# A change to a kernel

A Trainium2 kernel in raw Bass. Each change is traced through the code before it is run; then its result is given, and at the end why.

## The inputs

From the reference program:

~~~python
D_MODEL = 1024
BATCH = 1
SEQ = 512
DEPTH = 2
DEC_BATCH = 1
DEC_SEQ = 64
PAST_LEN = 256
CHUNK = 64
Q_BLOCK = 128
H_A = 8
HD_A = 64
W_A = H_A * HD_A
H_B = 8
HD_B = 64
W_B = H_B * HD_B
H_IDX = 8
D_IDX = 64
MAX_SELECT = 256
N_BUCKETS = 32
MAX_DISTANCE = 128
LN_EPS = 1e-5
ALPHA = (2 * DEPTH) ** 0.25
BETA = (8 * DEPTH) ** -0.25
SB_SCALE = HD_A ** -0.5
ATT_SCALE = HD_B ** -0.5
SPLIT_SIZES = (W_A, W_A, W_A, W_A, W_B, HD_B, HD_B, W_B, H_IDX * D_IDX, D_IDX, H_IDX, D_MODEL, D_MODEL)
D_IN = 4 * W_A + 2 * W_B + 2 * HD_B + H_IDX * D_IDX + D_IDX + H_IDX + 2 * D_MODEL
kernel_name = 'stickbreak_dsa_hybrid_stream_step'
_drawn_inputs = setup_inputs
def setup_inputs(seed: int = 0) -> dict:
    key = jax.random.key(seed)
    ks = jax.random.split(key, 18)
    nrm = jax.random.normal
    f32 = jnp.float32
    col_scale = jnp.concatenate([jnp.full((n,), s, f32) for n, s in zip(
        SPLIT_SIZES, (1.0, 1.0, BETA, 1.0, 1.0, 1.0, BETA, 1.0, 1.0, 1.0, 1.0, 1.0, 1.0))])
    return {
        'x_prompt': nrm(ks[0], (BATCH, SEQ, D_MODEL), f32),
        'x_sample': nrm(ks[1], (DEC_BATCH, DEC_SEQ, D_MODEL), f32),
        'cache_sb_k': nrm(ks[2], (DEPTH, DEC_BATCH, PAST_LEN, H_A, HD_A), f32),
        'cache_sb_v': BETA * nrm(ks[3], (DEPTH, DEC_BATCH, PAST_LEN, H_A, HD_A), f32),
        'cache_dsa_k': nrm(ks[4], (DEPTH, DEC_BATCH, PAST_LEN, HD_B), f32),
        'cache_dsa_v': BETA * nrm(ks[5], (DEPTH, DEC_BATCH, PAST_LEN, HD_B), f32),
        'cache_idx_k': nrm(ks[6], (DEPTH, DEC_BATCH, PAST_LEN, D_IDX), f32),
        'ln_in_g': 1.0 + 0.02 * nrm(ks[7], (D_MODEL,), f32),
        'ln_in_b': 0.02 * nrm(ks[8], (D_MODEL,), f32),
        'w_in': nrm(ks[9], (DEPTH, D_MODEL, D_IN), f32) * (D_MODEL ** -0.5) * col_scale,
        'b_in': 0.02 * nrm(ks[10], (DEPTH, D_IN), f32),
        'w_proj_a': nrm(ks[11], (DEPTH, W_A, D_MODEL), f32) * (W_A ** -0.5),
        'w_proj_b': nrm(ks[12], (DEPTH, W_B, D_MODEL), f32) * (W_B ** -0.5),
        'w_out': nrm(ks[13], (DEPTH, D_MODEL, D_MODEL), f32) * (D_MODEL ** -0.5) * BETA,
        'ln_g': 1.0 + 0.02 * nrm(ks[14], (DEPTH, D_MODEL), f32),
        'ln_b': 0.02 * nrm(ks[15], (DEPTH, D_MODEL), f32),
        'rel_bias': 0.2 * nrm(ks[16], (N_BUCKETS, H_B), f32),
    }
def setup_inputs(seed=0):
    import zlib
    import numpy as np
    out = dict(_drawn_inputs(seed))
    spreads = {}
    factors = {'cache_sb_k': 8.0,
     'cache_sb_v': 8.0,
     'cache_dsa_k': 5.506,
     'cache_dsa_v': 4.447,
     'cache_idx_k': 4.958,
     'ln_in_g': 2.79,
     'ln_in_b': 2.923,
     'w_proj_b': 3.886,
     'rel_bias': 8.0}
    for name, (base, spread) in spreads.items():
        noise = np.random.default_rng([zlib.crc32(name.encode()), seed]).standard_normal(out[name].shape)
        drawn = base * np.exp(spread * noise) if base else spread * noise
        out[name] = __import__('jax').numpy.asarray(drawn.astype(out[name].dtype))
    for name, factor in factors.items():
        out[name] = (out[name] * factor).astype(out[name].dtype)
    return out
~~~

## The kernel

This version passes the check below. Parts that the changes do not touch are left out, as marked.

~~~python
import numpy as np
import concourse.bass as bass
from concourse import mybir
from contextlib import ExitStack
D = 1024
DEPTH = 2
SEQ = 512
DEC = 64
PAST = 256
TOK = DEC + SEQ
KEYS = PAST + TOK
NH = 8
HD = 64
W = NH * HD
# ... lines 15 to 18 left out
SCALE = HD ** -0.5
N_BUCKETS = 32
MAX_DISTANCE = 128
K8 = D // 128
HALF = TOK // 2
PAIRS = NH // 2
# ... lines 25 to 28 left out
SP_CLAMP = 40.0
SEL_PROMPT = min(256, SEQ // 4)
SEL_SAMPLE = min(256, (PAST + DEC) // 4)
REL = 384
# ... lines 33 to 40 left out
UNITS = ([("KI", 0)] + [("QI", m) for m in range(4)] + [("KV", 0)]
# ... lines 42 to 47 left out
CHUNKS = ([("KI", 0, 1), ("QI", 0, 2), ("QI", 1, 2), ("KV", 0, 1)]
# ... lines 49 to 53 left out
FIRST_UNIT = [sum(c[2] for c in CHUNKS[:n]) for n in range(NC + 1)]
# ... lines 55 to 67 left out
    return sum(1 for k, _ in UNITS[:u] if k != "PR")
BIAS_COL = {"QA": 0, "KA": 4, "VA": 8, "GA": 12, "QB": 16, "KV": 20, "GB": 21, "QI": 25, "KI": 29, "RA": 30, "RB": 38}
NBIAS = 46
# ... lines 71 to 74 left out
BT_ORDER = IDX + [("p", 0)]
N_B = len(BT_ORDER) * NH
def tile_of(kind, i):
    if kind == "s":
        return 0, 0, DEC, 0, PAST + DEC, 0, 0
    at = sum(128 * (j + 1) for j in range(i))
    return i + 1, DEC + 128 * i, 128, PAST + DEC, 128 * (i + 1), 320 + at - 128, 320 + at
N_SC = 320 + 256 + 384 + 512
N_MASK = 320 + 128 + 256 + 384 + 512
# ... lines 84 to 91 stand in the diff
    (y_prompt, y_sample, sbk_p, sbv_p, dk_p, dv_p, ik_p, sbk_s, sbv_s, dk_s, dv_s, ik_s) = outs
    scratch = nc.dram_tensor("rel_bias_rows", [128, NH, REL], f32, kind="Internal").ap()
    ctx = ExitStack()
    with ctx:
        def sb(name, shape, dt):
            return ctx.enter_context(nc.sbuf_tensor(name, shape, dt))
        def sem(name):
            return ctx.enter_context(nc.semaphore(name))
        x_nat = sb("x_nat", [128, 5, D], f32)
        xT_hi = sb("xT_hi", [128, K8, TOK], f32r)
        xT_lo = sb("xT_lo", [128, K8, TOK], f32r)
        raw = [sb(f"raw{s}", [128, 2048], f32) for s in range(2)]
        w_hi = [sb(f"w_hi{s}", [128, 1024], f32r) for s in range(2)]
        w_lo = [sb(f"w_lo{s}", [128, 1024], f32r) for s in range(2)]
# ... lines 106 to 112 stand in the diff
        bias = sb("bias", [128, NBIAS], f32)
        bias_q = sb("bias_q", [128, 8], f32)
        ki_nat = sb("ki_nat", [128, 5, HD + NH], f32)
        kv_nat = sb("kv_nat", [128, 7, 128], f32)
        stage = sb("stage", [128, 2, 640], f32)
        top8 = sb("top8", [128, 2, 8], f32)
        neg_max = sb("neg_max", [128, 4], f32)
        row_max = sb("row_max", [128, 4], f32)
        row_sum = sb("row_sum", [128, 4], f32)
        row_inv = sb("row_inv", [128, 4], f32)
        stats = sb("stats", [128, 5, 24], f32)
        mean_var = sb("mean_var", [128, 5, 2], f32)
        std = sb("std", [128, 5], f32)
# ... lines 126 to 138 stand in the diff
            v = attn[:, at:at + n]
            if len(shape) == 2:
                v = v.rearrange("p (a b) -> p a b", a=shape[0])
# ... lines 142 to 154 stand in the diff
        kb2 = view(o_x, 2, KEYS)
        ki2 = view(o_x + 2 * KEYS, 2, KEYS)
        score = view(o_x + 4 * KEYS, N_SC)
        tmp_T = view(o_x + 4 * KEYS + N_SC, 2, TOK)
# ... lines 159 to 174 stand in the diff
        s_const_b = sem("const_cast")
        s_rel = sem("rel_arrived")
        s_relw = sem("rel_widened")
# ... lines 178 to 198 left out
        s_zero = sem("zeros_written")
# ... lines 200 to 222 left out
        s_yb = sem("yb_evacuated")
        s_z = sem("z_done")
        s_min = sem("z_clamped")
# ... lines 226 to 231 stand in the diff
        s_ya = sem("ya_evacuated")
        s_gate = sem("y_gated")
        s_yhi = sem("y_hi_ready")
# ... lines 235 to 252 left out
        s_ka_st = [sem(f"ka_stored{s}") for s in range(2)]
        s_va_st = sem("va_stored")
        block = ctx.enter_context(nc.Block())
        def w_chunk(c, L):
            kind, n, _ = CHUNKS[c]
            slot = raw[c % 2]
# ... lines 259 to 271 left out
        def unit_views(u):
            kind, _ = UNITS[u]
            c = CHUNK_OF[u]
            at = u - FIRST_UNIT[c]
# ... lines 276 to 288 left out
        def y_head(act, L, i):
# ... lines 290 to 292 left out
            nc.scalar.activation(late_y_hi[:, i, :], qy[:, y_row(i), :],
                                 mybir.ActivationFunctionType.Copy).then_inc(s_yhi, 1)
        @block.sync
        def _(sp):
            sp.dma_start(x_nat[0:DEC, 0, :], A["x_sample"][0]).then_inc(s_xin, 16)
# ... lines 298 to 304 stand in the diff
            for L in range(DEPTH):
                for c0, c1, at, n in ((0, C_KB, 0, 128), (C_KB, C_KI, 20, 128), (C_KI, C_RA, 29, HD + NH),
                                      (C_RA, D_IN, 30, 128)):
                    r = L * NBIAS + at
                    sp.dma_start(bias_rows[r:r + (c1 - c0) // n, 0:n],
                                 A["b_in"][L, c0:c1].rearrange("(m p) -> m p", p=n)).then_inc(s_bias, 16)
            for L in range(DEPTH):
                for c in range(NC):
                    sp.wait_ge(s_lo, L * NU + 1 + (FIRST_UNIT[c - 1] if c >= 2 else 0))
                    for dst, src in w_chunk(c, L):
                        sp.dma_start(dst, src).then_inc(s_arr[c % 2], 16)
        @block.tensor
        def _(pe):
            mm = nc.tensor.matmul
# ... lines 319 to 326 left out
            nc.tensor.transpose(ps[:, 0, 0:nb], bias_rows[0:nb, :], ident[0:nb, 0:nb]).then_inc(s_biasT, 1)
            for L in range(DEPTH):
# ... lines 329 to 345 left out
                def dense(u):
                    kind, m = UNITS[u]
                    pe.wait_ge(s_lo, L * NU + u + 2)
                    _, hi, lo = unit_views(u)
# ... lines 350 to 398 left out
                for ti, (kind, i) in enumerate(IDX):
                    tt, t0, n, k0, nk, _, _ = tile_of(kind, i)
# ... lines 401 to 428 left out
                pe.wait_ge(s_zero, L * 6 + 6)
                def logits(s):
                    ti, h = divmod(s, NH)
                    kind, i = BT_ORDER[ti]
                    tt, t0, n, k0, nk, _, mk = tile_of(kind, i)
# ... lines 434 to 437 left out
                def transpose_probs(s):
                    ti, h = divmod(s, NH)
                    _, _, n, _, nk, _, _ = tile_of(*BT_ORDER[ti])
# ... lines 441 to 443 left out
                    for b in range((nk + 127) // 128):
                        kn = min(128, nk - 128 * b)
# ... lines 446 to 448 left out
                def weigh_values(p):
                    ti, m = divmod(p, PAIRS)
                    kind, i = BT_ORDER[ti]
                    _, _, n, _, nk, _, _ = tile_of(kind, i)
# ... lines 453 to 456 left out
                    for b in range(nb):
                        kn = min(128, nk - 128 * b)
                        tile = {0: 5, 1: 6, 2: 0}[b] if kind == "s" else b + 1
                        for hh in range(2):
                            last = mm(ps[64 * hh:64 * hh + 64, 6 + p % 2, 0:n], kv_nat[0:kn, tile, HD:2 * HD],
                                      prob_T[0:kn, (2 * p + hh) % 4, n * b:n * b + n],
                                      start=(b == 0), stop=(b == nb - 1))
                    last.then_inc(s_pv, 1)
                for s in range(N_B + 6):
                    if s < N_B:
                        logits(s)
                    if 3 <= s < N_B + 3:
                        transpose_probs(s - 3)
# ... lines 470 to 554 stand in the diff
                    for half in range(2):
                        u = N_WO + 2 * n + half
                        pe.wait_ge(s_lo, L * NU + u + 2)
                        if n == 0 and half == 0:
                            pe.wait_ge(s_mlo, L * 8 + 8)
                        _, hi, lo = unit_views(u)
                        for t, (t0, nt) in enumerate(TILES):
# ... lines 562 to 572 left out
        def _(act):
            act_f = nc.scalar.activation
            def norm_steps(done):
                for t in range(6):
                    if t < 5:
                        act.wait_ge(s_mv, done + t + 1)
                        act_f(std[:, t:t + 1], mean_var[:, t, 1:2], ACT.Sqrt, bias=one_eps[:, 1:2]).then_inc(s_std, 1)
                    if t >= 1:
                        act.wait_ge(s_shift, done + t)
                        row = x_nat[:, t - 1, :]
                        act_f(row, row, ACT.Identity, scale=rstd[:, t - 1:t], bias=shift[:, t - 1:t]).then_inc(s_norm, 1)
            for h in range(NH):
                act.wait_ge(s_relp, h + 1)
                act_f(rows[:, h, :], ps[:, h, 0:REL], ACT.Copy).then_inc(s_relc, 1)
# ... lines 587 to 590 left out
            act.dma_start(bias_near[:, :, :],
                          bass.AP(scratch.tensor, 127, [[NH * REL - 1, 128], [REL, NH], [1, 256]])).then_inc(s_bn, 16)
            act.wait_ge(s_biasT, 1)
            act_f(bias_all[:, :], ps[:, 0, 0:DEPTH * NBIAS], ACT.Copy).then_inc(s_biasall, 1)
            act.wait_ge(s_biasall, 1)
            for L in range(DEPTH):
                def head(u):
# ... lines 598 to 606 left out
                    src, hi, _ = unit_views(u)
                    act_f(hi, src, ACT.Copy).then_inc(s_hi, 1)
                def evacuate(u):
# ... lines 610 to 615 left out
                    def put(dst, func=ACT.Identity, b=None, scale=1.0, s=src):
                        return act_f(dst.rearrange("p (a n) -> p a n", a=2), s, func,
                                     bias=bias[0:rows_in, col:col + 1] if b is None else b, scale=scale)
                    if kind in ("KI", "KV"):
                        last = put(tmp_T[0:rows_in, 0 if kind == "KI" else 1, :])
                    elif kind == "QI":
                        last = put(qy[:, m, :])
                    elif kind == "QB":
                        last = put(qy[:, 4 + m, :], b=bias_q[:, 4 + m:5 + m], scale=SCALE)
# ... lines 625 to 634 stand in the diff
                        if m == 0:
                            act.wait_ge(s_dup, L * 64 + 64)
                        if m == 1:
# ... lines 638 to 640 left out
                        last = put(tmp_T[:, m % 2, :])
                    elif kind in ("GA", "GB"):
# ... lines 643 to 645 left out
                        else:
                            act.wait_ge(s_ka_st[i], L * 64 + 64)
# ... lines 648 to 665 left out
                act_f(bias[:, :], bias_all[:, L * NBIAS:(L + 1) * NBIAS], ACT.Copy).then_inc(s_biasq, 1)
                act.wait_ge(s_biasq, L * 3 + 1)
                act_f(bias_q[:, 0:4], bias[:, 0:4], ACT.Copy, scale=SCALE).then_inc(s_biasq, 1)
                act_f(bias_q[:, 4:8], bias[:, 16:20], ACT.Copy, scale=SCALE).then_inc(s_biasq, 1)
# ... lines 670 to 675 left out
                act_f(ki_nat[:, :, :], ps[:, 4, 0:360].rearrange("p (t c) -> p t c", t=5), ACT.Copy).then_inc(s_kinev, 1)
# ... lines 677 to 688 left out
                for ti, (kind, i) in enumerate(IDX):
                    _, _, n, _, nk, _, _ = tile_of(kind, i)
# ... lines 691 to 696 left out
                def token_major(j):
# ... lines 698 to 702 left out
                    elif kind == "KA":
                        dst = stage[:, m % 2, :].rearrange("p (t n) -> p t n", t=5)
                        if m >= 2:
                            act.wait_ge(s_ka_st[m % 2], L * 64 + 32)
# ... lines 707 to 710 left out
                    act_f(dst, src, ACT.Copy).then_inc(s_trev, 1)
# ... lines 712 to 717 left out
                def exp_row(s):
                    ti, h = divmod(s, NH)
                    _, _, n, _, nk, _, _ = tile_of(*BT_ORDER[ti])
# ... lines 721 to 725 left out
                def move_probs(s):
                    ti, h = divmod(s, NH)
                    _, _, n, _, nk, _, _ = tile_of(*BT_ORDER[ti])
# ... lines 729 to 733 left out
                    if nk % 128:
                        last = act_f(prob_T[0:nk % 128, s % 4, n * full:n * full + n],
# ... lines 736 to 738 left out
                act.wait_ge(s_mask, L * N_IDX + N_IDX)
                for s in range(N_B + 3):
                    if s < N_B:
# ... lines 742 to 778 stand in the diff
                    head(u + 2)
                    if n >= 1:
                        y_head(act, L, n - 1)
                y_head(act, L, 7)
                for u in range(U[("RA", 0)], N_WO):
# ... lines 784 to 787 left out
                    if kind == "PR":
                        act.wait_ge(s_pr, L * 8 + m + 1)
                        act_f(late_m_hi[:, m, :], qy[:, sig_slot("RA", m), :], ACT.Copy).then_inc(s_mhi, 1)
# ... lines 791 to 794 left out
        def _(dve):
            v = nc.vector
            v.memset(one_eps[:, 0:1], 1.0).then_inc(s_const_b, 1)
# ... lines 798 to 808 stand in the diff
                                rel_in[0:N_BUCKETS, h:h + 1], ALU.mult, ALU.mult).then_inc(s_relw, 1)
            def norm_stats(t, n):
                v.bn_stats(stats[:, t, 6 * n:6 * n + 6], x_nat[:, t, 256 * n:256 * n + 256]).then_inc(s_bnst, 1)
# ... lines 812 to 836 left out
            for L in range(DEPTH):
                for t, (t0, n) in enumerate(TILES):
                    for kk in range(2):
# ... lines 840 to 842 left out
                        v.tensor_tensor(xT_lo[:, 4 * kk:4 * kk + 4, t0:t0 + n],
                                        ps[:, 4 + i % 4, 0:4 * n].rearrange("p (k n) -> p k n", k=4), hi,
                                        ALU.subtract).then_inc(s_xlo, 1)
                for buf in (ki2, kb2):
                    for hh in range(2):
# ... lines 848 to 854 stand in the diff
                def accumulate(ti):
                    kind, i = IDX[ti]
                    tt, _, n, _, nk, sc, _ = tile_of(kind, i)
# ... lines 858 to 871 left out
                for ti, (kind, i) in enumerate(IDX):
                    tt, _, n, _, nk, sc, mk = tile_of(kind, i)
# ... lines 874 to 888 left out
                def masked_logits(s):
                    ti, h = divmod(s, NH)
                    _, _, n, _, nk, _, _ = tile_of(*BT_ORDER[ti])
# ... lines 892 to 902 left out
                def normalise(s):
                    ti, h = divmod(s, NH)
                    _, _, n, _, nk, _, _ = tile_of(*BT_ORDER[ti])
# ... lines 906 to 913 left out
                def yb_out(p):
                    ti, m = divmod(p, PAIRS)
                    _, t0, n, _, _, _, _ = tile_of(*BT_ORDER[ti])
                    dve.wait_ge(s_pv, L * (N_B // 2) + p + 1)
                    v.tensor_copy(qy[:, m, t0:t0 + n], ps[:, 6 + p % 2, 0:n]).then_inc(s_yb, 1)
                for s in range(N_B + 7):
                    if s < N_B:
                        masked_logits(s)
                    if 1 <= s < N_B + 1:
# ... lines 923 to 971 stand in the diff
                    dve.wait_ge(s_ev, L * (N_WO - 8) + act_evacs(u) + 1)
                    y = qy[:, y_row(i), :]
                    v.tensor_tensor(y, y, stage[:, i % 2, 0:TOK], ALU.mult).then_inc(s_gate, 1)
                for m in range(8):
                    u = U[("PR", m)]
                    dve.wait_ge(s_ev, L * (N_WO - 8) + act_evacs(u))
                    for i, kind in enumerate(("RA", "RB")):
# ... lines 979 to 981 left out
                        v.tensor_tensor(sg, sg, ps[:, 2 * (g % 2):2 * (g % 2) + 2, 0:HALF], ALU.mult).then_inc(s_mul, 1)
# ... lines 983 to 999 left out
        def _(pool):
# ... lines 1001 to 1005 left out
            for L in range(DEPTH):
                def rest(u):
                    pool.wait_ge(s_hi, L * NU + u + 1)
                    src, hi, lo = unit_views(u)
                    g.tensor_tensor(lo, src, hi.bitcast(f32), ALU.subtract).then_inc(s_lo, 1)
# ... lines 1011 to 1034 left out
                g.dma_start(ik_s[LS, 0].rearrange("o t d -> (o t) d"), ki_nat[0:DEC, 0, 0:HD]).then_inc(s_ki_st, 16)
                g.dma_start(ik_p[LS, 0].rearrange("o (t p) d -> p (o t) d", p=128), ki_nat[:, 1:5, 0:HD]).then_inc(s_ki_st, 16)
                def store(j):
                    pool.wait_ge(s_trev, L * N_TR + j + 1)
                    kind, m = TR[j]
                    if kind == "KV":
                        for c, (o_s, o_p) in enumerate(((dk_s, dk_p), (dv_s, dv_p))):
                            g.dma_start(o_s[LS, 0].rearrange("o t d -> (o t) d"),
                                        kv_nat[0:DEC, 0, HD * c:HD * c + HD]).then_inc(s_kv_st, 16)
                            g.dma_start(o_p[LS, 0].rearrange("o (t p) d -> p (o t) d", p=128),
                                        kv_nat[:, 1:5, HD * c:HD * c + HD]).then_inc(s_kv_st, 16)
                    elif kind == "KA":
                        s = stage[:, m % 2, :].rearrange("p (t n) -> p t n", t=5)
                        g.dma_start(sbk_s[LS, 0, :, 2 * m:2 * m + 2].rearrange("o t h d -> (o t) (h d)"),
                                    s[0:DEC, 0, :]).then_inc(s_ka_st[m % 2], 16)
                        g.dma_start(sbk_p[LS, 0, :, 2 * m:2 * m + 2].rearrange("o (t p) h d -> p (o t) (h d)", p=128),
                                    s[:, 1:5, :]).then_inc(s_ka_st[m % 2], 16)
                    elif m == 3:
                        g.dma_start(sbv_s[LS, 0].rearrange("o t h d -> (o t) (h d)"), v_a[0:DEC, 0, :]).then_inc(s_va_st, 16)
                        g.dma_start(sbv_p[LS, 0].rearrange("o (t p) h d -> p (o t) (h d)", p=128),
                                    v_a[:, 1:5, :]).then_inc(s_va_st, 16)
# ... lines 1056 to 1063 left out
                for s in range(N_B):
                    ti, h = divmod(s, NH)
                    kind, i = BT_ORDER[ti]
                    _, _, n, _, nk, _, mk = tile_of(kind, i)
# ... lines 1068 to 1070 left out
                    if kind == "s":
                        far, bn = PAST - 128, bias_near[0:n, h, 0:128 + DEC]
                    elif i:
                        far, bn = nk - 256, bias_near[:, h, :]
                    else:
                        far, bn = 0, bias_near[:, h, 128:256]
                    mb = mask_bias[0:n, s % 2, :]
# ... lines 1078 to 1083 stand in the diff
                    g.tensor_tensor(late_y_lo[:, i, :], qy[:, y_row(i), :], late_y_hi[:, i, :].bitcast(f32),
                                    ALU.subtract).then_inc(s_ylo, 1)
                for u in range(U[("RA", 0)], N_WO):
                    kind, m = UNITS[u]
                    if kind == "PR":
                        pool.wait_ge(s_mhi, L * 8 + m + 1)
                        g.tensor_tensor(late_m_lo[:, m, :], qy[:, sig_slot("RA", m), :],
                                        late_m_hi[:, m, :].bitcast(f32), ALU.subtract).then_inc(s_mlo, 1)
                    rest(u + 2)
                pool.wait_ge(s_mlo, L * 8 + 8)
                g.dma_start(gb[:, 0, :], A["ln_g"][LS, :].rearrange("o n -> (o n)").partition_broadcast(128)).then_inc(s_gb, 16)
                g.dma_start(gb[:, 1, :], A["ln_b"][LS, :].rearrange("o n -> (o n)").partition_broadcast(128)).then_inc(s_gb, 16)
# ... lines 1096 to 1102 left out
            g.dma_start(y_sample[0], x_nat[0:DEC, 0, :]).then_inc(s_out, 16)
# ... lines 1104 to 1107 left out
            for s in range(2):
                pool.wait_ge(s_ka_st[s], DEPTH * 64)
            pool.wait_ge(s_va_st, DEPTH * 32)
def constants():
# ... lines 1112 to 1118 left out
    half, exact = N_BUCKETS // 2, N_BUCKETS // 4
# ... lines 1120 to 1132 left out
def kernel(**inputs):
# ... lines 1134 to 1136 left out
    arrays, A = {}, {}
    given = {n: np.ascontiguousarray(inputs[n]) for n in INS} | constants()
    for name, a in given.items():
        arrays[f"in_{name}"] = a
        A[name] = nc.dram_tensor(f"in_{name}", a.shape, mybir.dt.from_np(a.dtype), kind="ExternalInput").ap()
# ... lines 1142 to 1145 left out
~~~

## The check

Each version is built for the chip and then run in the instruction-level simulator with its race detector on. The run must end, and the outputs must be finite and agree with the reference within bounds. A version can fail by a data race, a semaphore race, a deadlock, NaN or inf, wrong values, a read of memory that it has not written, or a refusal by the build. The simulator fills memory that was never written with NaN and refuses most reads of bytes that still belong to an earlier tile. The race detector takes semaphore waits and drains, with what follows from them, as order. Queue order serves between TensorE's matmuls and transposes, except in the row-tile case below; on another engine it does not order a compute instruction's write after an earlier compute instruction's read, whatever the distance. It also counts as data races, when nothing orders them, two engines on one PSUM bank and 32-partition quadrant, reads included; two matmuls from different row tiles of one tiling mode into one bank and quadrant; and two Pool instructions in which different Q7 cores both read or both write the same 16 partitions, the cores being counted from each operand's start partition. A wait on an engine's compute instruction covers its earlier compute instructions. Most reads of SBUF or PSUM bytes last written under another tensor's name are refused, padding included.

## Change 1, to the kernel above

~~~diff
--- before.py
+++ after.py
@@ -84,8 +84,16 @@
 TR = [("KV", 0)] + [("KA", m) for m in range(4)] + [("VA", m) for m in range(4)]
 TR_AFTER = {U[x] + 1: j for j, x in enumerate(TR)}
 N_TR = len(TR)
-A_BLOCKS = [3, 2, 1, 0]
-SP_AT = {3: 0, 2: 256, 1: 768, 0: 1536}
+A_CHUNKS = 3
+NP = PAIRS * A_CHUNKS
+Z_SLOTS = 3
+SP_SLOTS = 4
+Z_BLOCKS = {0: [(2, 0, 256), (3, 256, 128)], 1: [(1, 0, 384)], 2: [(0, 0, 512)]}
+Z_SAMPLE = {0: [(1, 0), (2, 1)], 1: [(0, 0)], 2: []}
+S_COL = 384
+SP_AT = {j: (c, at) for c, blocks in Z_BLOCKS.items() for j, at, _ in blocks}
+SS_AT = {b: (c, hh) for c, blocks in Z_SAMPLE.items() for b, hh in blocks}
+SS_KEYS = (128, 128, DEC)
 def build(nc, A, outs):
     f32, f32r, bf16 = mybir.dt.float32, mybir.dt.float32r, mybir.dt.bfloat16
     ALU, ACT, AX = mybir.AluOpType, mybir.ActivationFunctionType, mybir.AxisListType
@@ -106,7 +114,8 @@
         qy = sb("qy", [128, 8, TOK], f32)
         bias_near = sb("bias_near", [128, NH, 256], f32)
         mask = sb("mask", [128, N_MASK], bf16)
-        const = sb("const", [128, 5, 128], f32)
+        ident = sb("ident", [128, 128], f32)[:, :]
+        tri_r = sb("tri_r", [128, 2, 128], f32r)
         ident_b = sb("ident_b", [128, 128], bf16)
         causal_b = sb("causal_b", [128, 128], bf16)
         bias_all = sb("bias_all", [128, DEPTH * NBIAS], f32)
@@ -126,13 +135,18 @@
         rstd = sb("rstd", [128, 5], f32)
         shift = sb("shift", [128, 5], f32)
         one_eps = sb("one_eps", [128, 2], f32)
-        REGION = 2 * 8 * TOK * 2
+        REGION = 19712
         with nc.sbuf_tensor("attn", [128, REGION], f32) as attn:
             pass
+        with ExitStack() as layout:
+            layout.enter_context(nc.sbuf_tensor("below_sp", [128, REGION - 2 * SP_SLOTS * 1024], f32))
+            sp_hi = layout.enter_context(nc.sbuf_tensor("sp_hi", [128, SP_SLOTS, 2, 512], f32r))
+            sp_lo = layout.enter_context(nc.sbuf_tensor("sp_lo", [128, SP_SLOTS, 2, 512], f32r))
         late_y_hi = sb("late_y_hi", [128, 8, TOK], f32r)
         late_y_lo = sb("late_y_lo", [128, 8, TOK], f32r)
         late_m_hi = sb("late_m_hi", [128, 8, TOK], f32r)
         late_m_lo = sb("late_m_lo", [128, 8, TOK], f32r)
+        sb("above_late", [128, REGION - 4 * 8 * TOK], f32)
         def view(at, *shape):
             n = int(np.prod(shape))
             assert at + n <= REGION, (at, n)
@@ -142,13 +156,14 @@
             if len(shape) == 3:
                 v = v.rearrange("p (a b c) -> p a b c", a=shape[0], b=shape[1])
             return v
-        o_qd, o_kt = 0, PAIRS * 2 * TOK
+        o_qs, o_kt = PAIRS * SEQ, PAIRS * SEQ + PAIRS * 2 * DEC
         o_v = o_kt + PAIRS * KEYS
         o_x = o_v + 7 * W
-        q_diag = view(o_qd, PAIRS, 2, TOK)
-        past_a = view(o_qd, 2, W)
-        past_b = view(o_qd + 2 * W, 2, 128)
-        past_i = view(o_qd + 2 * W + 256, 2, 128)
+        q_a = view(0, PAIRS, SEQ)
+        q_s = view(o_qs, PAIRS, 2, DEC)
+        past_a = view(0, 2, W)
+        past_b = view(2 * W, 2, 128)
+        past_i = view(2 * W + 256, 2, 128)
         kT_a = view(o_kt, PAIRS, KEYS)
         v_a = view(o_v, 7, W)
         relu = view(o_v, 3, 512)
@@ -159,16 +174,16 @@
         prob = view(o_x + 2 * KEYS, 4, 512)
         prob_T = view(o_x + 2 * KEYS + 2048, 4, 512)
         mask_bias = view(o_x + 2 * KEYS + 4096, 2, 512)
-        e_buf = view(o_x, 2, 2, 512)
-        sp_buf = view(o_x + 2048, 2560)
-        a_buf = view(o_x + 2048 + 2560, 2, 2, 512)
-        sp_sample = stage[:, 0, 0:384]
+        e_slot = [view(o_x, 2, 512), view(o_x + 1024, 2, 512), stage[:, :, 0:512]]
+        assert o_x + 2048 + 2 * SP_SLOTS * 1024 == REGION
+        const = view(NH * REL + 64 + REL + NH * 128 + 128, 4, 128)
         rows = view(0, NH, REL)
         rel_in = view(NH * REL, NH)
         onehot = view(NH * REL + 64, REL)
         rel_wide = view(NH * REL + 64 + REL, NH, 128)
         bias_rows = view(NH * REL + 64 + REL + NH * 128, 128)
-        ident, neg_tri, neg_one, causal_f, admit_f = (const[:, n, :] for n in range(5))
+        neg_tri, neg_one, causal_f, admit_f = (const[:, n, :] for n in range(4))
+        tri, ones = (tri_r[:, n, :] for n in range(2))
         gb = qy[:, 0:4, :].rearrange("p m t -> p (m t)")[:, 0:2 * D].rearrange("p (a n) -> p a n", a=2)
         ps = ctx.enter_context(nc.psum_tensor("ps", [128, 8, 512], f32))
         s_const = sem("const_arrived")
@@ -226,6 +241,8 @@
         s_e = sem("exp_z_ready")
         s_ln = sem("log_ready")
         s_sp = sem("softplus_ready")
+        s_sphi = sem("softplus_hi_ready")
+        s_splo = sem("softplus_lo_ready")
         s_lw = sem("log_weights_done")
         s_aw = sem("weights_ready")
         s_av = sem("ya_done")
@@ -298,7 +315,8 @@
             sp.dma_start(x_nat[:, 1:5, :], A["x_prompt"][0].rearrange("(t p) d -> p t d", p=128)).then_inc(s_xin, 16)
             sp.dma_start(gb[:, 0, :], A["ln_in_g"].partition_broadcast(128)).then_inc(s_gb_in, 16)
             sp.dma_start(gb[:, 1, :], A["ln_in_b"].partition_broadcast(128)).then_inc(s_gb_in, 16)
-            sp.dma_start(const[:, :, :], A["const"]).then_inc(s_const, 16)
+            sp.dma_start(ident, A["const"][:, 0, :]).then_inc(s_const, 16)
+            sp.dma_start(const[:, :, :], A["const"][:, 1:5, :]).then_inc(s_const, 16)
             sp.dma_start(rel_in[0:N_BUCKETS, :], A["rel_bias"]).then_inc(s_rel, 16)
             sp.dma_start(onehot[0:N_BUCKETS, :], A["onehot"]).then_inc(s_rel, 16)
             sp.wait_ge(s_biasz, 1)
@@ -470,85 +488,82 @@
                     if s >= 6 and s % 2 == 0:
                         weigh_values((s - 6) // 2)
                 pe.wait_ge(s_yb, L * (N_B // 2) + N_B // 2)
-                def stick_z(q):
-                    m, r = divmod(q, 5)
-                    if q >= 3:
-                        pe.wait_ge(s_aw, L * 5 * PAIRS + q - 2)
-                    if r < 4:
-                        i = A_BLOCKS[r]
-                        n = SEQ - 128 * i
+                def stick_z(p):
+                    m, c = divmod(p, A_CHUNKS)
+                    slot = 2 * (p % Z_SLOTS)
+                    if p >= Z_SLOTS:
+                        pe.wait_ge(s_aw, L * NP + p - Z_SLOTS + 1)
+                    for n, (i, at, w) in enumerate(Z_BLOCKS[c]):
+                        keys = PAST + DEC + 128 * i
                         for hh in range(2):
-                            out = ps[:, 2 * (q % 3) + hh, 0:n]
-                            mm(out, kT_a[:, m, PAST + DEC + 128 * i:PAST + DEC + 128 * i + 128],
-                               q_diag[:, m, hh, DEC + 128 * i:TOK], start=True, stop=True)
-                            last = mm(out[:, 0:128], ident_b[:, :], causal_b[:, :], start=False, stop=True,
-                                      skip_group_check=True)
-                    else:
-                        for b in range(3):
-                            kn = 128 if b < 2 else DEC
-                            mm(ps[0:kn, 2 * (q % 3), 128 * b:128 * b + 128], kT_a[:, m, 128 * b:128 * b + kn],
-                               q_diag[:, m, :, 0:DEC], start=(b == 0), stop=True, skip_group_check=True)
+                            half = slice(64 * hh, 64 * hh + 64)
+                            mm(ps[:, slot + hh, at:at + w], kT_a[half, m, keys:keys + 128],
+                               q_a[half, m, 128 * i:SEQ], start=(n == 0), stop=True, skip_group_check=True)
+                    for b, bank in Z_SAMPLE[c]:
+                        kn = SS_KEYS[b]
+                        mm(ps[0:kn, slot + bank, S_COL:S_COL + 128], kT_a[:, m, 128 * b:128 * b + kn],
+                           q_s[:, m, :, :], start=False, stop=True, skip_group_check=True)
+                    for i, at, w in Z_BLOCKS[c]:
                         for hh in range(2):
-                            last = mm(ps[0:DEC, 2 * (q % 3), 256 + DEC * hh:256 + DEC * hh + DEC],
-                                      ident_b[0:DEC, 0:DEC], causal_b[0:DEC, 0:DEC], start=False, stop=True,
-                                      skip_group_check=True)
+                            last = mm(ps[:, slot + hh, at:at + 128], ident_b[:, :], causal_b[:, :], start=False,
+                                      stop=True, skip_group_check=True)
+                    for b, bank in Z_SAMPLE[c]:
+                        if b == 2:
+                            for hh in range(2):
+                                at = S_COL + DEC * hh
+                                last = mm(ps[0:DEC, slot + bank, at:at + DEC], ident_b[0:DEC, 0:DEC],
+                                          causal_b[0:DEC, 0:DEC], start=False, stop=True, skip_group_check=True)
                     last.then_inc(s_z, 1)
-                def stick_sum(q):
-                    m, r = divmod(q, 5)
-                    pe.wait_ge(s_sp, L * 6 * PAIRS + 6 * m + r + (2 if r == 4 else 1))
-                    if r < 4:
-                        i = A_BLOCKS[r]
-                        for hh in range(2):
+                def stick_sum(p):
+                    m, c = divmod(p, A_CHUNKS)
+                    slot = 2 * (p % Z_SLOTS)
+                    pe.wait_ge(s_splo, L * NP + p + 1)
+                    for hh in range(2):
+                        for i, at, w in Z_BLOCKS[c]:
                             for j in range(i, 4):
+                                cj, at_j = SP_AT[j]
                                 nj = SEQ - 128 * j
-                                at = SP_AT[j] + nj * hh
-                                last = mm(ps[:, 2 * (q % 3) + hh, 128 * (j - i):128 * (j - i) + nj],
-                                          neg_tri if j == i else neg_one, sp_buf[:, at:at + nj],
+                                for part in (sp_hi, sp_lo):
+                                    last = mm(ps[:, slot + hh, at + 128 * (j - i):at + 128 * (j - i) + nj],
+                                              tri if j == i else ones,
+                                              part[:, (A_CHUNKS * m + cj) % SP_SLOTS, hh, at_j:at_j + nj],
+                                              start=False, stop=True, skip_group_check=True)
+                    for b, bank in Z_SAMPLE[c]:
+                        for j in range(b, 3):
+                            cj, bank_j = SS_AT[j]
+                            for part in (sp_hi, sp_lo):
+                                last = mm(ps[0:SS_KEYS[b], slot + bank, S_COL:S_COL + 128],
+                                          (tri if j == b else ones)[0:SS_KEYS[j], 0:SS_KEYS[b]],
+                                          part[0:SS_KEYS[j], (A_CHUNKS * m + cj) % SP_SLOTS, bank_j, S_COL:S_COL + 128],
                                           start=False, stop=True, skip_group_check=True)
-                    else:
-                        for b in range(3):
-                            for j in range(b, 3):
-                                kj = 128 if j < 2 else DEC
-                                kb = 128 if b < 2 else DEC
-                                lhs = (neg_tri if j == b else neg_one)[0:kj, 0:kb]
-                                last = mm(ps[0:kb, 2 * (q % 3), 128 * b:128 * b + 128], lhs,
-                                          sp_sample[0:kj, 128 * j:128 * j + 128], start=False, stop=True,
-                                          skip_group_check=True)
                     last.then_inc(s_lw, 1)
-                def stick_values(q):
-                    m, r = divmod(q, 5)
-                    pe.wait_ge(s_aw, L * 5 * PAIRS + q + 1)
-                    if r == 0 and m >= 1:
-                        pe.wait_ge(s_ya, L * 2 * PAIRS + 2 * m - 1)
-                    if r == 4 and m >= 1:
+                def stick_values(p):
+                    m, c = divmod(p, A_CHUNKS)
+                    a = e_slot[p % Z_SLOTS]
+                    pe.wait_ge(s_aw, L * NP + p + 1)
+                    if c == 0 and m >= 1:
                         pe.wait_ge(s_ya, L * 2 * PAIRS + 2 * m)
-                    if r < 4:
-                        i = A_BLOCKS[r]
-                        n = SEQ - 128 * i
+                    for i, at, w in Z_BLOCKS[c]:
                         for hh in range(2):
                             last = mm(ps[64 * hh:64 * hh + 64, 6, 128 * i:SEQ],
                                       v_a[:, i + 1, 128 * m + 64 * hh:128 * m + 64 * hh + 64],
-                                      a_buf[:, q % 2, hh, 0:n], start=(r == 0), stop=(r == 3), skip_group_check=True)
-                        last.then_inc(s_av, 1)
-                    else:
-                        for b in range(3):
-                            kn = 128 if b < 2 else DEC
-                            tile = (5, 6, 0)[b]
-                            for hh in range(2):
-                                last = mm(ps[64 * hh:64 * hh + 64, 7, 0:DEC],
-                                          v_a[0:kn, tile, 128 * m + 64 * hh:128 * m + 64 * hh + 64],
-                                          a_buf[0:kn, q % 2, 0, 128 * b + DEC * hh:128 * b + DEC * hh + DEC],
-                                          start=(b == 0), stop=(b == 2), skip_group_check=True)
-                        last.then_inc(s_av, 1)
-                nq = 5 * PAIRS
-                for q in range(nq + 3):
-                    if 2 <= q < nq + 2:
-                        stick_sum(q - 2)
-                    if q < nq:
-                        stick_z(q)
-                    if q >= 3:
-                        stick_values(q - 3)
-                pe.wait_ge(s_aw, L * nq + nq)
+                                      a[:, hh, at:at + w], start=(i == 2), stop=(i == 0), skip_group_check=True)
+                    for b, bank in Z_SAMPLE[c]:
+                        kn, tile = SS_KEYS[b], (5, 6, 0)[b]
+                        for hh in range(2):
+                            last = mm(ps[64 * hh:64 * hh + 64, 7, 0:DEC],
+                                      v_a[0:kn, tile, 128 * m + 64 * hh:128 * m + 64 * hh + 64],
+                                      a[0:kn, bank, S_COL + DEC * hh:S_COL + DEC * hh + DEC],
+                                      start=(b == 1), stop=(b == 0), skip_group_check=True)
+                    last.then_inc(s_av, 1)
+                for p in range(NP + 3):
+                    if p < NP:
+                        stick_z(p)
+                    if p >= 3:
+                        stick_values(p - 3)
+                    if 2 <= p < NP + 2:
+                        stick_sum(p - 2)
+                pe.wait_ge(s_aw, L * NP + NP)
                 for u in range(U[("GA", 0)], N_WO):
                     dense(u)
                 for n in range(4):
@@ -625,10 +640,14 @@
                     elif kind == "QA":
                         if m == 0:
                             act.wait_ge(s_zero, L * 6 + 6)
+                        b0 = 2 * (g % 2)
                         for hh in range(2):
                             p = slice(64 * hh, 64 * hh + 64)
-                            last = put(q_diag[p, m, hh, :], b=bias_q[p, m:m + 1], scale=SCALE,
-                                       s=ps[p, 2 * (g % 2):2 * (g % 2) + 2, 0:HALF])
+                            act_f(q_s[p, m, hh, :], ps[p, b0, 0:DEC], ACT.Identity, bias=bias_q[p, m:m + 1], scale=SCALE)
+                        act_f(q_a[:, m, 0:HALF - DEC], ps[:, b0, DEC:HALF], ACT.Identity, bias=bias_q[:, m:m + 1],
+                              scale=SCALE)
+                        last = act_f(q_a[:, m, HALF - DEC:SEQ], ps[:, b0 + 1, 0:HALF], ACT.Identity,
+                                     bias=bias_q[:, m:m + 1], scale=SCALE)
                     elif kind == "KA":
                         last = put(kT_a[:, m, PAST:KEYS])
                     elif kind == "VA":
@@ -742,37 +761,21 @@
                         exp_row(s)
                     if s >= 3:
                         move_probs(s - 3)
-                nq = 5 * PAIRS
-                def log_term(q):
-                    m, r = divmod(q, 5)
-                    if r < 4:
-                        n = SEQ - 128 * A_BLOCKS[r]
-                        views = [e_buf[:, q % 2, :, 0:n]]
-                    else:
-                        views = [e_buf[0:128, q % 2, 0, 0:256], e_buf[0:DEC, q % 2, 0, 256:384]]
-                    for i, v in enumerate(views):
-                        at = L * 6 * PAIRS + 6 * m + r + i + 1
-                        act.wait_ge(s_min, at)
-                        act_f(v, v, ACT.Exp).then_inc(s_e, 1)
-                        act.wait_ge(s_e, at)
-                        act_f(v, v, ACT.Ln, bias=one_eps[0:v.shape[0], 0:1]).then_inc(s_ln, 1)
-                def weights(q):
-                    m, r = divmod(q, 5)
-                    act.wait_ge(s_lw, L * nq + q + 1)
-                    if q >= 2:
-                        act.wait_ge(s_av, L * nq + q - 1)
-                    if r < 4:
-                        n = SEQ - 128 * A_BLOCKS[r]
-                        last = act_f(a_buf[:, q % 2, :, 0:n], ps[:, 2 * (q % 3):2 * (q % 3) + 2, 0:n], ACT.Exp)
-                    else:
-                        act_f(a_buf[:, q % 2, 0, 0:256], ps[:, 2 * (q % 3), 0:256], ACT.Exp)
-                        last = act_f(a_buf[0:DEC, q % 2, 0, 256:384], ps[0:DEC, 2 * (q % 3), 256:384], ACT.Exp)
-                    last.then_inc(s_aw, 1)
-                for q in range(nq + 2):
-                    if q >= 2:
-                        weights(q - 2)
-                    if q < nq:
-                        log_term(q)
+                def log_term(p):
+                    e = e_slot[p % Z_SLOTS]
+                    act.wait_ge(s_min, L * NP + p + 1)
+                    act_f(e, e, ACT.Exp).then_inc(s_e, 1)
+                    act.wait_ge(s_e, L * NP + p + 1)
+                    act_f(e, e, ACT.Ln, bias=one_eps[:, 0:1]).then_inc(s_ln, 1)
+                def weights(p):
+                    act.wait_ge(s_lw, L * NP + p + 1)
+                    act_f(e_slot[p % Z_SLOTS], ps[:, 2 * (p % Z_SLOTS):2 * (p % Z_SLOTS) + 2, :],
+                          ACT.Exp).then_inc(s_aw, 1)
+                for p in range(NP + 2):
+                    if p >= 2:
+                        weights(p - 2)
+                    if p < NP:
+                        log_term(p)
                 for n in range(8):
                     u = U[("GA", 0)] + n
                     evacuate(u)
@@ -798,11 +801,12 @@
             v.memset(one_eps[:, 1:2], LN_EPS).then_inc(s_const_b, 1)
             v.memset(bias_rows[:, :], 0.0).then_inc(s_biasz, 1)
             v.memset(x_nat[DEC:128, 0, :], 0.0).then_inc(s_const_b, 1)
-            dve.wait_ge(s_const, 16)
+            dve.wait_ge(s_const, 32)
+            v.tensor_copy(tri_r[:, :, :], const[:, 0:2, :]).then_inc(s_const_b, 1)
             v.tensor_copy(ident_b[:, :], ident).then_inc(s_const_b, 1)
             v.tensor_copy(causal_b[:, :], causal_f).then_inc(s_const_b, 1)
             v.tensor_copy(mask[:, 320:448], admit_f).then_inc(s_const_b, 1)
-            dve.wait_ge(s_const_b, 6)
+            dve.wait_ge(s_const_b, 7)
             dve.wait_ge(s_rel, 32)
             for h in range(NH):
                 v.tensor_scalar(rel_wide[0:N_BUCKETS, h, :], neg_one[0:N_BUCKETS, :], -1.0,
@@ -848,7 +852,7 @@
                         v.memset(buf[64 * (1 - hh):64 * (1 - hh) + 64, hh, :], 0.0).then_inc(s_zero, 1)
                 dve.wait_ge(s_pastT, L + 1)
                 for hh in range(2):
-                    v.memset(q_diag[64 * (1 - hh):64 * (1 - hh) + 64, :, hh, :], 0.0).then_inc(s_zero, 1)
+                    v.memset(q_s[64 * (1 - hh):64 * (1 - hh) + 64, :, hh, :], 0.0).then_inc(s_zero, 1)
                 n_top = 0
                 dve.wait_ge(s_kinev, L + 1)
                 N_TOP = 2 * (3 * (SEL_PROMPT // 8) + SEL_SAMPLE // 8) + 3
@@ -923,49 +927,40 @@
                         normalise(s - 1)
                     if s >= 7 and s % 2 == 1:
                         yb_out((s - 7) // 2)
-                nq = 5 * PAIRS
-                def z_views(q):
-                    r = q % 5
-                    if r < 4:
-                        i = A_BLOCKS[r]
-                        n = SEQ - 128 * i
-                        return [(ps[:, 2 * (q % 3):2 * (q % 3) + 2, 0:n], e_buf[:, q % 2, :, 0:n],
-                                 sp_buf[:, SP_AT[i]:SP_AT[i] + 2 * n].rearrange("p (a n) -> p a n", a=2))]
-                    return [(ps[0:p, 2 * (q % 3), a:b], e_buf[0:p, q % 2, 0, a:b], sp_sample[0:p, a:b])
-                            for p, a, b in ((128, 0, 256), (DEC, 256, 384))]
-                def clamp(q):
-                    m, r = divmod(q, 5)
-                    dve.wait_ge(s_z, L * nq + q + 1)
-                    for z, e, _ in z_views(q):
-                        v.tensor_scalar(e, z, SP_CLAMP, None, ALU.min).then_inc(s_min, 1)
-                def softplus(q):
-                    m, r = divmod(q, 5)
-                    if r == 0 and m >= 1:
-                        dve.wait_ge(s_lw, L * nq + q - 1)
-                    if q == 4:
+                def clamp(p):
+                    dve.wait_ge(s_z, L * NP + p + 1)
+                    if p >= Z_SLOTS:
+                        dve.wait_ge(s_av, L * NP + p - Z_SLOTS + 1)
+                    elif p == Z_SLOTS - 1:
                         dve.wait_ge(s_ka_st[0], L * 64 + 64)
-                    if r == 4 and m >= 1:
-                        dve.wait_ge(s_lw, L * nq + q - 4)
-                    for i, (z, e, sp_) in enumerate(z_views(q)):
-                        dve.wait_ge(s_ln, L * 6 * PAIRS + 6 * m + r + i + 1)
-                        v.tensor_tensor(sp_, z, e, ALU.max).then_inc(s_sp, 1)
+                        dve.wait_ge(s_ka_st[1], L * 64 + 64)
+                    v.tensor_scalar(e_slot[p % Z_SLOTS], ps[:, 2 * (p % Z_SLOTS):2 * (p % Z_SLOTS) + 2, :], SP_CLAMP,
+                                    None, ALU.min).then_inc(s_min, 1)
+                def softplus(p):
+                    e = e_slot[p % Z_SLOTS]
+                    dve.wait_ge(s_ln, L * NP + p + 1)
+                    v.tensor_tensor(e, ps[:, 2 * (p % Z_SLOTS):2 * (p % Z_SLOTS) + 2, :], e, ALU.max).then_inc(s_sp, 1)
+                    if p >= SP_SLOTS:
+                        old = p - SP_SLOTS
+                        dve.wait_ge(s_lw, L * NP + old + (A_CHUNKS - 1 - old % A_CHUNKS) + 1)
+                    dve.wait_ge(s_sp, L * NP + p + 1)
+                    v.tensor_copy(sp_hi[:, p % SP_SLOTS, :, :], e).then_inc(s_sphi, 1)
                 def ya_out(m, which):
-                    dve.wait_ge(s_av, L * nq + 5 * m + (4 if which == 0 else 5))
                     if which == 0:
+                        dve.wait_ge(s_av, L * NP + A_CHUNKS * m + 2)
+                        v.tensor_copy(qy[:, 4 + m, 0:DEC], ps[:, 7, 0:DEC]).then_inc(s_ya, 1)
+                    else:
+                        dve.wait_ge(s_av, L * NP + A_CHUNKS * m + 3)
                         v.tensor_copy(qy[:, 4 + m, DEC:TOK], ps[:, 6, :]).then_inc(s_ya, 1)
-                    else:
-                        v.tensor_copy(qy[:, 4 + m, 0:DEC], ps[:, 7, 0:DEC]).then_inc(s_ya, 1)
-                for q in range(nq + 4):
-                    if 1 <= q < nq + 1:
-                        softplus(q - 1)
-                    if q < nq:
-                        if q >= 2:
-                            dve.wait_ge(s_sp, L * 6 * PAIRS + 6 * ((q - 2) // 5) + (q - 2) % 5 + (2 if (q - 2) % 5 == 4 else 1))
-                        clamp(q)
-                    if q >= 4:
-                        m, r = divmod(q - 4, 5)
-                        if r >= 3:
-                            ya_out(m, r - 3)
+                for p in range(NP + 4):
+                    if 1 <= p < NP + 1:
+                        softplus(p - 1)
+                    if p < NP:
+                        clamp(p)
+                    if p >= 4:
+                        m, c = divmod(p - 4, A_CHUNKS)
+                        if c >= 1:
+                            ya_out(m, c - 1)
                 dve.wait_ge(s_ya, L * 2 * PAIRS + 2 * PAIRS)
                 for i in range(8):
                     u = U[("GA", 0)] + i
@@ -1078,6 +1073,10 @@
                     if h < 2 and far:
                         g.tensor_copy(mb[:, 0:far], mask[0:n, mk:mk + far])
                     g.tensor_tensor(mb[:, far:nk], mask[0:n, mk + far:mk + nk], bn, ALU.add).then_inc(s_mb, 1)
+                for p in range(NP):
+                    pool.wait_ge(s_sphi, L * NP + p + 1)
+                    g.tensor_tensor(sp_lo[:, p % SP_SLOTS, :, :], e_slot[p % Z_SLOTS],
+                                    sp_hi[:, p % SP_SLOTS, :, :].bitcast(f32), ALU.subtract).then_inc(s_splo, 1)
                 for i in range(8):
                     rest(U[("GA", 0)] + 2 + i)
                     pool.wait_ge(s_yhi, L * 8 + i + 1)
~~~

### Trace

1. The diff in order.
 - Constants: `A_CHUNKS = 3`, `NP = 12`, `Z_SLOTS = 3`, `SP_SLOTS = 4` and the block tables.
 - Tensors: `const` becomes `ident` plus `tri_r`; the four other constants move into an `attn` view. `REGION` goes from 18432 to 19712; `sp_hi`, `sp_lo` and `above_late` are new.
 - Views: `q_diag` becomes `q_a` and `q_s`; `kT_a` and `v_a` move down; `e_slot` has three entries, the third in `stage`.
 - Semaphores: new `s_sphi` and `s_splo`; two DMAs on `s_const`; one more `s_const_b`.
 - PE: `stick_z`, `stick_sum`, `stick_values`, banks 0-5, 6 and 7.
 - ACT: QA evacuation, `log_term`, `weights`.
 - DVE: `tri_r` copy, `q_s` zeros, `clamp`, `softplus`, `ya_out`.
 - Pool: a loop that writes `sp_lo`.

2. Does SBUF still hold everything? Bytes per partition: `x_nat` 20480, `xT` 36864, `raw` 16384, `w_hi` and `w_lo` 16384, `qy` 18432, `bias_near` 8192, `mask` 3200, `ident` 512, `tri_r` 1024, `ident_b` and `causal_b` 512, the bias tensors 584, `ki_nat` 1440, `kv_nat` 3584, `stage` 5120, small statistics 716, the region 78848. The total is 212276. The Trainium skill's SBUF page gives about 208 KiB usable. It fits by about 550 bytes; rounding the small tensors to 32 adds about 170.

3. Do the views agree? `o_qs` = 2048, `o_kt` = 2560, `o_v` = 5888, `o_x` = 9472. 9472 + 2048 + 8192 = 19712, so the assertion holds. `sp_hi` starts at 11520 and `sp_lo` at 15616, just past `e_slot[1]`. `const` at 4672 to 5184 sits after `bias_rows`. Its readers are early DVE instructions, and `s_relw`, PE, `s_relp` and ACT follow them. The past loads and the code that moves past keys are among the left-out lines.

4. Constants: `s_const` reaches 32 and DVE waits for 32. `s_const_b` gets two `one_eps` memsets, the `x_nat` memset and four copies, which is 7, matching `dve.wait_ge(s_const_b, 7)`. Any PE wait on these is in left-out lines.

5. QA evacuation: `q_s` takes columns 0:64 of bank `b0`, `q_a[:, m, 0:224]` takes 64:288, and `q_a[:, m, 224:512]` takes 288 columns of the next bank. Widths match. `last` follows the other three on ACT, so its increment covers them. The `s_zero` wait covers the past transposes, through `s_pastT`.

6. PSUM groups in `stick_z`: chunk 0 writes bank 0 columns 0:256 with `start=True`, which clears the bank's bits, then 256:384 and 384:512 without it, so those overwrite. The 64-row tiles put `hh` 0 and `hh` 1 in different banks. The later 64-row `ident_b[0:DEC, 0:DEC]` lands in bank 1 after `hh` 1's row tile, but its output has 64 partitions against 128. No clear conflict of row tiles of one mode.

7. Names and legality: `sp_hi` is written whole by DVE and `sp_lo` whole by Pool before PE reads. `e_slot` is written whole by `clamp`. Pool touches only SBUF. `softplus` has one PSUM input. Columns 384:512 of chunk 1's second bank and rows 64:128 of chunk 0's sample block 2 hold older PSUM data; the reads of it feed no matmul operand that is used.

8. Loop starts, L = 0. PE at trip p runs `stick_z(p)`, then `stick_values(p - 3)`, then `stick_sum(p - 2)`. DVE runs `softplus(p - 1)`, `clamp(p)`, then `ya_out` for p - 4. Trip 2: `stick_sum(0)` needs `s_splo` 1, from Pool after `softplus(0)` in DVE trip 1. ACT `weights(0)` gives `s_aw` 1. Trip 3: `stick_z(3)` needs `s_aw` 1; `stick_values(0)` gives `s_av` 1; `clamp(3)` needs `s_z` 4 and `s_av` 1. Satisfied.

9. Middle trips. `clamp(4)` needs `s_av` 2, from `stick_values(1)` in PE trip 4. `softplus(4)` in DVE trip 5 needs `s_lw` ≥ 0 + 2 + 1 = 3, from `stick_sum(2)` in PE trip 4, whose `s_splo` 3 comes from `softplus(2)`. `clamp(5)` needs `s_av` 3, from `stick_values(2)` in PE trip 5. DVE trip 5 then has p - 4 = 1, c = 1, so `ya_out(0, 0)` runs and `s_ya` becomes 1.

10. Trip 6, where m becomes 1. On PE `stick_z(6)` needs `s_aw` 4, from `weights(3)` in ACT trip 5; it needs `stick_sum(3)`, which PE trip 5 issued. So `s_z` reaches 7. Next `stick_values(3)`: m = 1, c = 0, so `pe.wait_ge(s_ya, L * 2 * PAIRS + 2 * m)` waits for `s_ya` ≥ 2.

11. Which instruction gives the second `s_ya`? `ya_out(0, 1)`, called in DVE trip 6, since p - 4 = 2 gives c = 2. In that trip `clamp(6)` comes first. Its wait is `dve.wait_ge(s_av, L * NP + p - Z_SLOTS + 1)`, which is 6 - 3 + 1 = 4.

12. Can `s_av` reach 4 without `stick_values(3)`? Each `stick_values` increments once: calls 0, 1 and 2 give 3, and the fourth increment is `stick_values(3)` itself. That call is held on `s_ya` ≥ 2. `s_ya` stands at 1, and its other increments all lie after `clamp(6)` on DVE. So DVE waits for `s_av` 4 and PE waits for `s_ya` 2, each owed by the other. Both are queue-ordered waits, so no timing avoids the cycle.

13. Could the bank-6 wait be met by the first increment? No: `ya_out(0, 0)` only moves bank 7. The wait asks for 2 because bank 6 needs `ya_out(0, 1)`, which needs `s_av` 3, already available, but sits behind `clamp(6)` in program order. `softplus(5)` ahead of it needs `s_lw` 3 and passes.

14. Weighing. The space is tight but adds up, the constant waits count correctly, and no visible race or unwritten read precedes trip 6. The cycle at trip 6 of layer 0 is met on every schedule, between `clamp(6)` and `stick_values(3)`. The forecast is a hang, with DVE on `s_av` 4 and PE on `s_ya` 2.

Verdict before the run: it deadlocks (chance of passing: 3 in 100).

### Result

The version deadlocked.

~~~text
DeadlockException: Deadlock detected!
simulate(): machine quiescent with 67 timeline(s) still parked — deadlock:
  core 0 I-100: parked on SemWait { wait: SyncWait { sync_type: semaphore, id: 114, ant_name: Some("lo_ready"), wait_mode: sem_ge_imm, wait_value: Some(27), wait_reg: None }, receive_overhead_ns: 0 }
  core 0 I-11268: parked on SemWait { wait: SyncWait { sync_type: semaphore, id: 160, ant_name: Some("ya_done"), wait_mode: sem_ge_imm, wait_value: Some(4), wait_reg: None }, receive_overhead_ns: 7 }
  core 0 I-12919: parked on SemWait { wait: SyncWait { sync_type: semaphore, id: 156, ant_name: Some("softplus_hi_ready"), wait_mode: sem_ge_imm, wait_value: Some(7), wait_reg: None }, receive_overhead_ns: 35 }
[cut]
~~~

## Trying a fix

Steps 10 to 13 found it: I-11268, parked on `ya_done` (`s_av`) ≥ 4, is `clamp(6)`; `softplus_hi_ready` 7 is Pool waiting behind it. The message is cut before any `s_ya` wait. `ya_out(0, 1)` must precede `clamp(6)`.

~~~diff
--- before.py
+++ after.py
@@ -956,10 +956,10 @@
                     if 1 <= p < NP + 1:
                         softplus(p - 1)
-                    if p < NP:
-                        clamp(p)
                     if p >= 4:
                         m, c = divmod(p - 4, A_CHUNKS)
                         if c >= 1:
                             ya_out(m, c - 1)
+                    if p < NP:
+                        clamp(p)
                 dve.wait_ge(s_ya, L * 2 * PAIRS + 2 * PAIRS)
                 for i in range(8):
~~~

At trip 6, `ya_out(0, 1)` needs only `s_av` 3, given by `stick_values(2)` in PE trip 5; it raises `s_ya` to 2 and frees `stick_values(3)`, which gives `clamp(6)` its 4. Trips 9 and 12 follow the same pattern. No count or space changes. Left-out waits and PSUM columns never rewritten by the new chunks may hide a second fault, but the printed orders agree, so a pass is likely. Chance of passing: 82 in 100.

The patched version passed the check.

The pass bears out the reordering, though the patched version was not run on a chip. It cures the fault without new waits: `ya_out` at trip p asks `s_av` for p - 3, one less than `clamp(p)` asks. It gives up only the clamp's place ahead of the copy. The forecast's "Trips 9 and 12 follow the same pattern" fails for trip 12: under `if p < NP:` no `clamp(12)` runs.

## Why change 1 failed

The rule comes from the code: each engine runs its queue in order, so a wait must not precede, in its own queue, an instruction that the party it waits for cannot go on without. Before the change `clamp` had no `s_av` wait: the weights had their own `a_buf`, and ACT held the wait. Now `e_slot` holds both, so `clamp` needs it. By the code's own waits a chip would hang too (not run).

The trace in hindsight. The forecast of a hang was right, and steps 10 to 13 decided it. Recounted, `softplus(5)` needs `s_lw` 1 + 1 + 1 = 3, and the message's Pool wait confirms step 13, that `softplus(5)` got through.

Steps 3 and 4 left the past moves and PE's constant waits to unprinted lines. The pass of the patched version settles these and the open doubts of steps 2, 6 and 7 for the checker: space, row tiles and stale columns are unchanged in it.

To carry over. When a wait is added to an engine's queue, as here when one buffer took over another's role and its reuse wait moved, check whether that queue places the new wait before an instruction that the awaited engine needs, here an evacuation. Run the trip where the outer index first steps in the awaited call, here m in `stick_values` at trip p = 6.
